# A change to a kernel

A Trainium2 kernel in raw Bass. Each change is traced through the code before it is run; then its result is given, and at the end why.

## The inputs

From the reference program:

~~~python
D_MODEL = 1024
BATCH = 1
SEQ = 2048
DEPTH = 1
CHUNK = 64
N_META = 16
HEAD_DIM = 64
A_HEADS = 8
A_KV_HEADS = 2
A_WINDOW = 128
A_WINDOW_CHUNKS = A_WINDOW // CHUNK
B_HEADS = 8
B_KV_RANK = 128
IDX_HEADS = 8
IDX_DIM = 64
TOPK_MAX = 256
B_Q_BLOCK = 64
D_FF = -(-8 * D_MODEL // (3 * 256)) * 256
DEEPNORM_ALPHA = (2 * DEPTH) ** 0.25
DEEPNORM_BETA = (8 * DEPTH) ** -0.25
A_Q = A_HEADS * HEAD_DIM
A_KV = A_KV_HEADS * HEAD_DIM
B_Q = B_HEADS * HEAD_DIM
IN_COLS = (A_Q, A_KV, A_KV, B_Q, B_KV_RANK, IDX_HEADS * IDX_DIM, IDX_DIM, IDX_HEADS, 2 * D_MODEL)
IN_WIDTH = sum(IN_COLS)
kernel_name = "hybrid_swa_sink_dsa_gated_deepnorm"
_drawn_inputs = setup_inputs
def setup_inputs(seed: int = 0) -> dict:
    key = jax.random.key(seed)
    ks = jax.random.split(key, 24)
    def nrm(k, shape, scale):
        return jax.random.normal(k, shape, jnp.float32) * scale
    beta = DEEPNORM_BETA
    return {
        "x": nrm(ks[0], (BATCH, SEQ, D_MODEL), 1.0),
        "meta_tokens": nrm(ks[1], (N_META, D_MODEL), 1.0),
        "ln0_g": 1.0 + nrm(ks[2], (D_MODEL,), 0.02),
        "ln0_b": nrm(ks[3], (D_MODEL,), 0.02),
        "w_in": nrm(ks[4], (DEPTH, D_MODEL, IN_WIDTH), D_MODEL ** -0.5),
        "b_gate": nrm(ks[5], (DEPTH, 2 * D_MODEL), 0.02),
        "kv_norm_g": 1.0 + nrm(ks[6], (DEPTH, B_KV_RANK), 0.02),
        "w_uk": nrm(ks[7], (DEPTH, B_HEADS, B_KV_RANK, HEAD_DIM), B_KV_RANK ** -0.5),
        "w_uv": nrm(ks[8], (DEPTH, B_HEADS, B_KV_RANK, HEAD_DIM), B_KV_RANK ** -0.5),
        "k_idx_g": 1.0 + nrm(ks[9], (DEPTH, IDX_DIM), 0.02),
        "k_idx_b": nrm(ks[10], (DEPTH, IDX_DIM), 0.02),
        "sinks": nrm(ks[11], (DEPTH, A_HEADS), 0.5),
        "w_o_a": nrm(ks[12], (DEPTH, A_Q, D_MODEL), A_Q ** -0.5 * beta),
        "w_o_b": nrm(ks[13], (DEPTH, B_Q, D_MODEL), B_Q ** -0.5 * beta),
        "w_out": nrm(ks[14], (DEPTH, D_MODEL, D_MODEL), D_MODEL ** -0.5 * beta),
        "ln1_g": 1.0 + nrm(ks[15], (DEPTH, D_MODEL), 0.02),
        "ln1_b": nrm(ks[16], (DEPTH, D_MODEL), 0.02),
        "w_ff_gate": nrm(ks[17], (DEPTH, D_MODEL, D_FF), D_MODEL ** -0.5),
        "w_ff_up": nrm(ks[18], (DEPTH, D_MODEL, D_FF), D_MODEL ** -0.5),
        "w_ff_down": nrm(ks[19], (DEPTH, D_FF, D_MODEL), D_FF ** -0.5 * beta),
        "ln2_g": 1.0 + nrm(ks[20], (DEPTH, D_MODEL), 0.02),
        "ln2_b": nrm(ks[21], (DEPTH, D_MODEL), 0.02),
    }
def setup_inputs(seed=0):
    import zlib
    import numpy as np
    out = dict(_drawn_inputs(seed))
    spreads = {}
    factors = {'meta_tokens': 8.0,
     'b_gate': 8.0,
     'kv_norm_g': 8.0,
     'k_idx_g': 5.134,
     'k_idx_b': 6.364,
     'sinks': 8.0,
     'ln1_g': 2.748,
     'ln1_b': 2.729,
     'ln2_g': 2.953,
     'ln2_b': 2.749}
    for name, (base, spread) in spreads.items():
        noise = np.random.default_rng([zlib.crc32(name.encode()), seed]).standard_normal(out[name].shape)
        drawn = base * np.exp(spread * noise) if base else spread * noise
        out[name] = __import__('jax').numpy.asarray(drawn.astype(out[name].dtype))
    for name, factor in factors.items():
        out[name] = (out[name] * factor).astype(out[name].dtype)
    return out
~~~

## The kernel

This version passes the check below. Parts that the changes do not touch are left out, as marked.

~~~python
from contextlib import ExitStack
import concourse.bass as bass
from concourse import mybir
ALU = mybir.AluOpType
ACT = mybir.ActivationFunctionType
AX = mybir.AxisListType.X
F32 = mybir.dt.float32
F32R = mybir.dt.float32r
I32 = mybir.dt.int32
BF16 = mybir.dt.bfloat16
P = 128
D = 1024
KT = D // P
SEQ = 2048
META = 16
L = SEQ + META
CHUNK = 64
# ... lines 18 to 22 left out
GROUP = 512
NG = SEQ // GROUP
TPG = GROUP // P
ALPHA = 2.0 ** 0.25
PAD = CHUNK
LP = L + PAD
BIG = 1e37
START = 1
# ... lines 31 to 45 left out
class Scope(ExitStack):
# ... lines 47 to 49 left out
    def sb(self, name, shape, dt=F32):
        return self.enter_context(self.nc.sbuf_tensor(f"{self.tag}_{name}", shape, dt))
    def ps(self, name, shape):
        return self.enter_context(self.nc.psum_tensor(f"{self.tag}_{name}", shape, F32))
    def sem(self, name):
        self.all_sems.append(self.enter_context(self.nc.semaphore(f"{self.tag}_{name}")))
        return self.all_sems[-1]
    def begin(self, sp):
        for sem in self.all_sems:
            sp.sem_inc(sem, START)
    def sems(self, name, n=2):
        return [self.sem(f"{name}{i}") for i in range(n)]
# ... lines 62 to 70 left out
def project(nc, x, meta_tokens, ln0_g, ln0_b, w_in, b_gate, h0, proj, v_nat):
    with Scope(nc, "pj") as s:
        h_hi, h_lo = s.sb("h_hi", [P, KT, L], F32R), s.sb("h_lo", [P, KT, L], F32R)
        ident = s.sb("ident", [P, P])
        zeros = s.sb("zeros", [P, PAD])
        half = s.sb("half", [P, 1])
        id_ready, zero_ready, zero_stored = s.sem("id_ready"), s.sem("zero_ready"), s.sem("zero_stored")
        with Scope(nc, "ln") as a:
# ... lines 79 to 87 left out
            x_loaded, x_free = a.sems("x_loaded"), a.sems("x_free")
            var_ready, rstd_ready = a.sem("var_ready"), a.sem("rstd_ready")
            h_ready, h_stored = a.sems("h_ready"), a.sems("h_stored")
            turned_ready, hi_ready, turned_free = a.sems("turned_ready"), a.sems("hi_ready"), a.sems("turned_free")
# ... lines 92 to 96 left out
            with nc.Block() as block:
                @block.sync
                def _(sp):
# ... lines 100 to 103 left out
                    def load(u, k, n, r):
                        sp.wait_ge(x_free[u], k + START)
                        src = meta_tokens if r is None else x[0, bass.ds(r, P), :]
# ... lines 107 to 109 left out
                    sp.dma_start(proj[R_KA:R_KA + P, 0:PAD], zeros[:, :]).then_inc(zero_stored, 16)
                    for half_cols in range(2):
                        sp.dma_start(v_nat[0:PAD, half_cols * 64:half_cols * 64 + 64], zeros[0:PAD, :]).then_inc(zero_stored, 16)
                    sp.wait_ge(zero_stored, 48 + START)
                @block.gpsimd
                def _(pool):
                    make_identity(nc, pool, ident, id_ready)
                    pool.memset(half[:, :], -0.5)
                    pool.memset(zeros[:, :], 0.0).then_inc(zero_ready, 1)
                    pool.drain()
                    def inverse_root(u, k, n, r):
                        pool.wait_ge(var_ready, 2 * k + u + 1 + START)
                        pool.tensor_tensor(rstd[u][0:n, :], var_eps[u][0:n, :], half[0:n, :], ALU.pow).then_inc(rstd_ready, 1)
                    tiles(pool, inverse_root)
                @block.vector
                def _(dve):
                    def statistics(u, k, n):
                        dve.wait_ge(x_loaded[u], 16 * (k + 1) + START)
                        for c in range(2):
                            dve.bn_stats(stats[u][0:n, c, :], xt[u][0:n, c * 512:c * 512 + 512])
                        dve.drain()
                        dve.bn_aggr(mean_var[u][0:n, :], stats[u][0:n, :, :])
                        dve.drain()
                        dve.tensor_scalar(var_eps[u][0:n, :], mean_var[u][0:n, 1:2], 1e-5, None, ALU.add).then_inc(var_ready, 1)
                        dve.wait_ge(turned_ready[u], k + START)
                        dve.wait_ge(h_stored[u], 16 * k + START)
                        dve.scalar_tensor_tensor(out=hb[u][0:n, :], in0=xt[u][0:n, :], scalar=mean_var[u][0:n, 0:1], in1=gain[0:n, :],
                                                 op0=ALU.subtract, op1=ALU.mult).then_inc(x_free[u], 1)
                    def low_part(u, k, n, col):
                        dve.wait_ge(hi_ready[u], k + 1 + START)
                        dve.tensor_tensor(h_lo[:, :, bass.ds(col, n)], turned[u][:, :, 0:n],
                                          f32(h_hi[:, :, bass.ds(col, n)]), ALU.subtract).then_inc(turned_free[u], 1)
                    def finish(u, k, n):
                        dve.drain()
                        dve.wait_ge(rstd_ready, 2 * k + u + 1 + START)
                        dve.scalar_tensor_tensor(out=hb[u][0:n, :], in0=hb[u][0:n, :], scalar=rstd[u][0:n, :], in1=shift[0:n, :],
                                                 op0=ALU.mult, op1=ALU.add).then_inc(h_ready[u], 1)
                    dve.wait_ge(gb_loaded, 32 + START)
                    statistics(0, 0, META)
                    finish(0, 0, META)
                    statistics(1, 0, P)
                    low_part(0, 0, META, 0)
                    finish(1, 0, P)
                    with dve.Fori(0, SEQ // P // 2 - 1) as i:
                        statistics(0, i + 1, P)
                        low_part(1, i, P, META + 2 * P * i)
                        finish(0, i + 1, P)
                        statistics(1, i + 1, P)
                        low_part(0, i + 1, P, META + 2 * P * i + P)
                        finish(1, i + 1, P)
                    last = SEQ // P // 2
                    statistics(0, last, P)
                    low_part(1, last - 1, P, L - 2 * P)
                    finish(0, last, P)
                    low_part(0, last, P, L - P)
                @block.tensor
                def _(pe):
                    pe.wait_ge(id_ready, 1 + START)
                    def turn(u, k, n, r):
                        pe.wait_ge(h_ready[u], k + 1 + START)
                        pe.wait_ge(turned_free[u], k + START)
                        for c in range(KT):
                            last = pe.transpose(turned[u][:, c, 0:n], hb[u][0:n, c * P:c * P + P], ident[0:n, 0:n])
                        last.then_inc(turned_ready[u], 1)
                    tiles(pe, turn)
                @block.scalar
                def _(act):
                    def high_part(u, k, n, r):
                        act.wait_ge(h_ready[u], k + 1 + START)
                        dst = h0[0:META, :] if r is None else h0[bass.ds(r + META, P), :]
                        act.dma_start(dst, hb[u][0:n, :]).then_inc(h_stored[u], 16)
                        act.wait_ge(turned_ready[u], k + 1 + START)
                        col = 0 if r is None else r + META
                        act.activation(h_hi[:, :, bass.ds(col, n)], turned[u][:, :, 0:n], ACT.Copy).then_inc(hi_ready[u], 1)
                    tiles(act, high_part)
                    act.wait_ge(h_stored[0], 16 * 9 + START)
                    act.wait_ge(h_stored[1], 16 * 8 + START)
        with Scope(nc, "in") as a:
            raw = [a.sb(f"raw{u}", [P, KT, P]) for u in range(2)]
            w_hi = [a.sb(f"w_hi{u}", [P, KT, P], F32R) for u in range(2)]
            w_lo = [a.sb(f"w_lo{u}", [P, KT, P], F32R) for u in range(2)]
            row = [a.sb(f"row{u}", [P, L]) for u in range(2)]
            bias = [a.sb(f"bias{u}", [P, 1]) for u in range(2)]
            acc = [a.ps(f"acc{g}", [P, GROUP]) for g in range(NG)]
            acc_meta = [a.ps(f"acc_meta{u}", [P, GROUP]) for u in range(2)]
# ... lines 195 to 201 stand in the diff
                def _(sp):
                    a.begin(sp)
                    def load(u, k, gates):
                        sp.wait_ge(lo_ready[u], k + START)
                        first = (2 * k + u) * P
                        if gates:
                            first = first - (R_GATE - GATE_COL)
                        sp.dma_start(raw[u][:, :, :], w_in[0].rearrange("(k p) c -> p k c", p=P)[:, :, bass.ds(first, P)]).then_inc(w_loaded[u], 16)
                        if gates:
# ... lines 211 to 219 stand in the diff
                        for u in range(2):
                            store(u, k)
                            load(u, k + 1, False)
                    with sp.Fori(half_plain - 1, half_all - 1) as k:
                        for u in range(2):
                            store(u, k)
                            load(u, k + 1, True)
# ... lines 227 to 233 stand in the diff
                def _(pool):
                    with pool.Fori(0, half_all) as k:
                        for u in range(2):
                            pool.wait_ge(hi_ready[u], k + 1 + START)
                            pool.tensor_tensor(w_lo[u][:, :, :], raw[u][:, :, :], f32(w_hi[u][:, :, :]), ALU.subtract).then_inc(lo_ready[u], 1)
                @block.scalar
                def _(act):
                    def high_part(u, k, gates):
                        loaded(act, u, k, gates)
# ... lines 243 to 258 stand in the diff
                    with act.Fori(0, half_plain - 1) as k:
                        high_part(1, k, False)
                        evacuate(0, k)
                        high_part(0, k + 1, False)
                        evacuate(1, k)
                    high_part(1, half_plain - 1, False)
                    evacuate(0, half_plain - 1)
                    high_part(0, half_plain, True)
                    evacuate(1, half_plain - 1)
                    with act.Fori(half_plain, half_all - 1) as k:
                        high_part(1, k, True)
                        gate(0, k)
                        high_part(0, k + 1, True)
                        gate(1, k)
                    high_part(1, half_all - 1, True)
                    gate(0, half_all - 1)
                    gate(1, half_all - 1)
                @block.vector
# ... lines 277 to 286 stand in the diff
                def _(pe):
                    with pe.Fori(0, half_all) as k:
                        for u in range(2):
                            pe.wait_ge(hi_ready[u], k + 1 + START)
                            pe.wait_ge(lo_ready[u], k + 1 + START)
                            for g in range(NG + 1):
                                pe.wait_ge(acc_free[g], 2 * k + u + START)
                                out = acc[g][:, :] if g < NG else acc_meta[u][:, 0:META]
                                c0, c1 = (META + g * GROUP, META + (g + 1) * GROUP) if g < NG else (0, META)
                                for c in range(KT):
                                    last = matmul3(pe, out, w_hi[u][:, c, :], w_lo[u][:, c, :], h_hi[:, c, c0:c1],
                                                   h_lo[:, c, c0:c1], c == 0, c == KT - 1)
                                last.then_inc(acc_ready[g] if g < NG else w_free[u], 1)
def prepare_keys(nc, proj, kv_norm_g, k_idx_g, k_idx_b, v_nat, keys):
    c_nat, c_hi, c_lo, ki_hi, ki_lo = keys
    with Scope(nc, "ky") as s:
        ident, half = s.sb("ident", [P, P]), s.sb("half", [P, 2])
        cg, kg, kb = s.sb("cg", [P, P]), s.sb("kg", [P, DH]), s.sb("kb", [P, DH])
        cin = [s.sb(f"cin{u}", [P, P]) for u in range(2)]
        kin = [s.sb(f"kin{u}", [DH, P]) for u in range(2)]
        vin = [s.sb(f"vin{u}", [P, P]) for u in range(2)]
        junk = s.sb("junk", [P, P])
        stats = [s.sb(f"stats{u}", [P, 6]) for u in range(2)]
        mean_var = [s.sb(f"mv{u}", [P, 2]) for u in range(2)]
        square = [s.sb(f"square{u}", [P, 1]) for u in range(2)]
        var_eps = [s.sb(f"ve{u}", [P, 2]) for u in range(2)]
        rstd = [s.sb(f"rstd{u}", [P, 2]) for u in range(2)]
        cn = [s.sb(f"cn{u}", [P, P]) for u in range(2)]
        kn = [s.sb(f"kn{u}", [P, 2, DH]) for u in range(2)]
        vn = [s.sb(f"vn{u}", [P, P]) for u in range(2)]
        nat = [s.ps(f"nat{u}", [P, 512]) for u in range(2)]
        nat_k = [s.ps(f"nat_k{u}", [P, 512]) for u in range(2)]
        back = [s.ps(f"back{u}", [P, 512]) for u in range(2)]
        const_ready, g_loaded = s.sem("const_ready"), s.sem("g_loaded")
        loaded, nat_ready, square_ready = s.sems("loaded"), s.sems("nat_ready"), s.sems("square_ready")
        var_ready, rstd_ready, norm_ready, copied = s.sems("var_ready"), s.sems("rstd_ready"), s.sems("norm_ready"), s.sems("copied")
        back_ready, hi_ready, lo_ready, v_stored = s.sems("back_ready"), s.sems("hi_ready"), s.sems("lo_ready"), s.sems("v_stored")
        def tiles(eng, step):
            with eng.Fori(0, L // P // 2) as i:
                for u in range(2):
                    step(u, i, P, (2 * i + u) * P)
            step(0, L // P // 2, L % P, L - L % P)
        with nc.Block() as block:
            @block.sync
            def _(sp):
                s.begin(sp)
                sp.dma_start(cg[:, :], kv_norm_g.to_broadcast([P, P])).then_inc(g_loaded, 16)
                sp.dma_start(kg[:, :], k_idx_g.to_broadcast([P, DH])).then_inc(g_loaded, 16)
                sp.dma_start(kb[:, :], k_idx_b.to_broadcast([P, DH])).then_inc(g_loaded, 16)
                def load(u, k, n, j):
                    sp.wait_ge(nat_ready[u], k + START)
                    for dst, row, rows in ((cin, R_CB, P), (kin, R_KI, DH), (vin, R_VA, P)):
                        sp.dma_start(dst[u][0:rows, 0:n], proj[row:row + rows, bass.ds(j + PAD, n)]).then_inc(loaded[u], 16)
                tiles(sp, load)
            @block.gpsimd
            def _(pool):
                pool.memset(half[:, :], -0.5)
                make_identity(nc, pool, ident, const_ready)
                pool.drain()
                def step(u, k, n, j):
                    pool.wait_ge(var_ready[u], k + 1 + START)
                    pool.tensor_tensor(rstd[u][0:n, :], var_eps[u][0:n, :], half[0:n, :], ALU.pow).then_inc(rstd_ready[u], 1)
                    pool.wait_ge(norm_ready[u], k + 1 + START)
                    pool.tensor_copy(c_nat[0:n, bass.ds(j, P)], cn[u][0:n, :]).then_inc(copied[u], 1)
                tiles(pool, step)
            @block.tensor
            def _(pe):
                pe.wait_ge(const_ready, 1 + START)
                def step(u, k, n, j):
                    pe.wait_ge(loaded[u], 48 * (k + 1) + START)
                    pe.wait_ge(norm_ready[u], k + START)
                    pe.transpose(nat[u][0:n, 0:P], cin[u][:, 0:n], ident[:, :])
                    pe.transpose(nat_k[u][0:n, 0:DH], kin[u][:, 0:n], ident[0:DH, 0:DH])
                    pe.transpose(nat[u][0:n, P:2 * P], vin[u][:, 0:n], ident[:, :]).then_inc(nat_ready[u], 1)
                    pe.wait_ge(norm_ready[u], k + 1 + START)
                    pe.wait_ge(lo_ready[u], k + START)
                    pe.transpose(back[u][:, 0:n], cn[u][0:n, :], ident[0:n, 0:n])
                    pe.transpose(back[u][:, P:P + n], kn[u][0:n, :, :].rearrange("p a d -> p (a d)"), ident[0:n, 0:n]).then_inc(back_ready[u], 1)
                tiles(pe, step)
            @block.scalar
            def _(act):
                def step(u, k, n, j):
# ... lines 369 to 373 left out
                    act.dma_start(v_nat[bass.ds(j + PAD, n), :], vn[u][0:n, :]).then_inc(v_stored[u], 16)
                    act.wait_ge(back_ready[u], k + 1 + START)
                    act.activation(c_hi[:, bass.ds(j, n)], back[u][:, 0:n], ACT.Copy)
                    act.activation(ki_hi[:, bass.ds(j, n)], back[u][:, P:P + n], ACT.Copy).then_inc(hi_ready[u], 1)
# ... lines 378 to 381 left out
            def _(dve):
                dve.wait_ge(g_loaded, 48 + START)
                def step(u, k, n, j):
# ... lines 385 to 404 left out
                    dve.tensor_tensor(c_lo[:, bass.ds(j, n)], back[u][:, 0:n], f32(c_hi[:, bass.ds(j, n)]), ALU.subtract)
                    dve.tensor_tensor(ki_lo[:, bass.ds(j, n)], back[u][:, P:P + n], f32(ki_hi[:, bass.ds(j, n)]), ALU.subtract).then_inc(lo_ready[u], 1)
                tiles(dve, step)
def attention(nc, proj, v_nat, w_uk, w_uv, sinks, attn, keys):
    c_nat, c_hi, c_lo, ki_hi, ki_lo = keys
    with Scope(nc, "at") as s:
# ... lines 411 to 464 left out
        cand_ready, count_ready, count_seen = s.sems("cand_ready", TPG - DVE_TILES), s.sems("count_ready", TPG - DVE_TILES), s.sem("count_seen")
        cand_ready, count_ready = dict(zip(ACT_TILES, cand_ready)), dict(zip(ACT_TILES, count_ready))
        wi_ready = s.sem("wi_ready")
        big_ready, big_free = s.sems("big_ready"), s.sems("big_free")
        turn_ready, turn_free = s.sems("turn_ready"), s.sems("turn_free")
        pt_free = s.sems("pt_free")
        rel_free = s.sems("rel_free")
# ... lines 472 to 477 left out
        class Part:
            def __init__(self, g, half):
                self.g, self.half = g, half
                self.real = GROUP * g + GROUP // 2 * (half + 1)
# ... lines 482 to 500 left out
        class Group:
            def __init__(self, g):
                self.g = g
                self.parts = [Part(g, half) for half in range(2)]
                self.seen = [max(META + GROUP * g + P * (j + 1), META + TOPK) for j in range(TPG)]
        groups = [Group(g) for g in range(NG)]
# ... lines 507 to 532 left out
        with nc.Block() as block:
            @block.sync
            def _(sp):
# ... lines 536 to 539 left out
                for half in range(2):
                    sp.dma_start(k_win[half * DH:half * DH + DH, :, 0:META],
                                 proj[R_KA:R_KA + P, PAD:PAD + META].rearrange("(k d) c -> d k c", d=DH)).then_inc(w_loaded, 16)
                sp.dma_start(v_win[0:META, 0, :], v_nat[PAD:PAD + META, :]).then_inc(w_loaded, 16)
                def load_index(grp, t):
                    sp.wait_ge(qi_done, t + START)
                    cols = bass.ds(t * P + (PAD + META), P)
                    for half in range(2):
                        sp.dma_start(qi[half * DH:half * DH + DH, :, :],
                                     proj[R_QI:R_QI + 512, cols].rearrange("(h d) c -> d h c", d=DH)).then_inc(qi_loaded, 16)
                    sp.dma_start(wi[:, :], proj[R_WI:R_WI + HEADS, cols]).then_inc(qi_loaded, 16)
                def load(grp, t):
                    sp.wait_ge(win_done, t + START)
                    q0 = t * P + (PAD + META)
                    w0 = t * P + META
                    cols = bass.ds(q0, P)
                    win = bass.ds(w0, WIN)
                    sp.dma_start(qa[:, :, :], proj[R_QA:R_QA + 512, cols].rearrange("(j p) c -> p j c", p=P)).then_inc(q_loaded, 16)
                    sp.dma_start(qb[:, :, :], proj[R_QB:R_QB + 512, cols].rearrange("(j p) c -> p j c", p=P)).then_inc(q_loaded, 16)
                    for half in range(2):
                        sp.dma_start(k_win[half * DH:half * DH + DH, :, META:WA],
                                     proj[R_KA:R_KA + P, win].rearrange("(k d) c -> d k c", d=DH)).then_inc(q_loaded, 16)
                    sp.dma_start(v_win[META:WH, 0, :], v_nat[bass.ds(w0, WH - META), :]).then_inc(q_loaded, 16)
                    sp.dma_start(v_win[:, 1, :], v_nat[bass.ds(w0 + (WH - META), WH), :]).then_inc(q_loaded, 16)
# ... lines 564 to 566 left out
            def _(pool):
# ... lines 568 to 595 left out
                def judge(j, n):
                    pool.wait_ge(count_ready[j], n + 1 + START)
                    pool.sem_inc(count_seen, 1)
# ... lines 599 to 601 left out
                def next_power(j, scales):
# ... lines 603 to 611 left out
                    pool.sem_inc(cand_ready[j], 1)
# ... lines 613 to 618 left out
                def select(grp):
# ... lines 620 to 624 left out
                    for j in ACT_TILES:
                        pool.sem_inc(cand_ready[j], 1)
# ... lines 627 to 640 left out
                    for j in ACT_TILES:
                        pool.sem_inc(cand_ready[j], 1)
# ... lines 643 to 660 left out
            def _(pe):
# ... lines 662 to 668 left out
                def index(grp, t):
# ... lines 670 to 689 left out
                    pe.sem_inc(qi_done, 1)
                def attend(grp, t):
# ... lines 692 to 743 left out
                    def weigh(item):
                        u, k = grp.use("turn", item)
                        v, _ = grp.use("pt", item)
# ... lines 747 to 762 left out
                        if item == ("window", 3):
                            pe.drain()
                            pe.sem_inc(misc_ready, 1)
                            pe.sem_inc(win_done, 1)
# ... lines 767 to 797 left out
            def _(act):
# ... lines 799 to 803 left out
                def index(grp, t):
# ... lines 805 to 813 left out
                    act.sem_inc(relm_ready, 1)
                    act.sem_inc(misc_free, 1)
# ... lines 816 to 828 left out
                def attend(grp, t):
# ... lines 830 to 846 left out
                    def evacuate(item):
# ... lines 848 to 850 left out
                        rows, count = four[0][1], len(four)
                        act.wait_ge(turn_ready[u], k + 1 + START)
                        act.wait_ge(pt_free[v], kv + START)
                        act.activation(p_t[v][0:rows, 0:count, :], turn[u][0:rows, 0:count * P].rearrange("p (m q) -> p m q", m=count),
# ... lines 855 to 859 left out
                    def evacuate_product(branch, use_misc):
# ... lines 861 to 863 left out
                        act.sem_inc(raw_ready, 1)
                        act.sem_inc(misc_free, 1)
                    def store(branch):
# ... lines 867 to 871 left out
                        act.dma_start(attn[branch * 512:branch * 512 + 512, bass.ds(t * P, P)].rearrange("(j p) c -> p j c", p=P),
# ... lines 873 to 892 left out
            def _(dve):
# ... lines 894 to 910 left out
                dve.sem_inc(const_ready, 1)
                def index(grp, t):
                    w = grp.width
                    nb = len(grp.blocks)
                    def dst(a, b):
                        return score[:, bass.ds(grp.i + TPG // 2 * grp.half, 1), a:b].rearrange("p a c -> p (a c)")
# ... lines 917 to 922 left out
                    for h in range(HEADS):
# ... lines 924 to 932 left out
                        for b, (a0, wb) in enumerate(grp.blocks):
                            u, k = grp.use("big", h * nb + b)
                            v, _ = grp.use("rel", h * nb + b)
# ... lines 936 to 938 left out
                    dve.sem_inc(wi_ready, 1)
                def select(grp):
# ... lines 941 to 955 left out
                    dve.sem_inc(flipped, 1)
# ... lines 957 to 1035 left out
                def attend(grp, t):
# ... lines 1037 to 1040 left out
                    dve.scalar_tensor_tensor(out=dist[:, 0:w], in0=query_key[:, 0:w], scalar=t_col[:, :],
                                             in1=score[:, bass.ds(grp.i + TPG // 2 * grp.half, 1), 0:w].rearrange("p a c -> p (a c)"), op0=ALU.add, op1=ALU.max)
# ... lines 1043 to 1057 left out
                    def latent(h):
# ... lines 1059 to 1066 left out
                        for b, (a0, wb) in enumerate(grp.blocks):
                            u, k = grp.use("big", ("logits", h, b))
                            dve.wait_ge(big_ready[u], k + 1 + START)
                            dve.sem_inc(logits_seen, 1)
# ... lines 1071 to 1098 left out
def mix_and_ffn(nc, proj, attn, h0, w_o_a, w_o_b, w_out, ln1_g, ln1_b, w_gate, w_up, w_down, ln2_g, ln2_b, out):
    with Scope(nc, "ff") as s:
# ... lines 1101 to 1105 left out
        att = s.sb("att", [P, KT, GROUP])
        h1_hi, h1_lo = s.sb("h1_hi", [P, KT, GROUP], F32R), s.sb("h1_lo", [P, KT, GROUP], F32R)
        f_hi, f_lo = s.sb("f_hi", [P, FT, GROUP], F32R), s.sb("f_lo", [P, FT, GROUP], F32R)
        gates = [s.sb(f"gates{u}", [P, 2, GROUP]) for u in range(2)]
        part_a, part_b, mixed = s.sb("part_a", [P, GROUP]), s.sb("part_b", [P, GROUP]), s.sb("mixed", [P, GROUP])
# ... lines 1111 to 1113 left out
        bank = s.ps("bank", [P, 8, GROUP])
        const_ready, ln_loaded = s.sem("const_ready"), s.sem("ln_loaded")
        w_loaded, hi_ready, lo_ready, w_used = s.sems("w_loaded"), s.sems("hi_ready"), s.sems("lo_ready"), s.sems("w_used")
        att_loaded, att_hi, att_lo, h0_loaded = s.sem("att_loaded"), s.sem("att_hi"), s.sem("att_lo"), s.sem("h0_loaded")
        gates_loaded, gates_used = s.sems("gates_loaded"), s.sems("gates_used")
        mix_ready, mix_hi, mix_lo = s.sem("mix_ready"), s.sem("mix_hi"), s.sem("mix_lo")
        pair_free = s.sems("pair_free", TPG)
# ... lines 1121 to 1123 left out
        silu_ready, feat_ready, feat_hi, feat_lo = s.sem("silu_ready"), s.sems("feat_ready"), s.sem("feat_hi"), s.sem("feat_lo")
# ... lines 1125 to 1129 left out
        def piece(tile, k):
            return tile[:, bass.ds(k, 1), :].rearrange("p a c -> p (a c)")
        with nc.Block() as block:
            @block.sync
            def _(sp):
# ... lines 1135 to 1137 left out
                cols = lambda w, c: w.rearrange("(k p) c -> p k c", p=P)[:, :, bass.ds(c * P, P)]
                rows = lambda w, c: w[bass.ds(c * P, P), :]
                as_k = lambda t: t[:, :].rearrange("p (k c) -> p k c", c=P)
                def load_att(g):
                    sp.wait_ge(att_lo, KT * g + START)
                    sp.dma_start(att[:, :, :], attn.rearrange("(k p) c -> p k c", p=P)[:, :, bass.ds(g * GROUP, GROUP)]).then_inc(att_loaded, 16)
                def group(g, more):
# ... lines 1145 to 1148 left out
                    with sp.Fori(0, 4) as i:
                        for u in range(2):
# ... lines 1151 to 1153 left out
                            for b in range(2):
                                sp.dma_start(gates[u][:, b, :], proj[bass.ds(c * P + R_GATE + b * D, P), bass.ds(g * GROUP + PAD + META, GROUP)]).then_inc(gates_loaded[u], 16)
                    for u in range(2):
                        chunk(u, M, [(raw[u][:, :], rows(w_out, u))])
                    sp.wait_ge(out_stored, 16 * TPG * g + START)
                    sp.dma_start(resid[:, :, :], h0[bass.ds(g * GROUP + META, GROUP), :].rearrange("(a p) d -> p a d", p=P)).then_inc(h0_loaded, 16)
                    with sp.Fori(1, 4) as i:
                        for u in range(2):
                            chunk(u, M + i, [(raw[u][:, :], rows(w_out, 2 * i + u))])
# ... lines 1163 to 1167 left out
                    with sp.Fori(0, FT // 2) as i:
                        for u in range(2):
                            chunk(u, Z + i, [(raw[u][:, :], rows(w_down, 2 * i + u))])
                load_att(0)
                with sp.Fori(0, NG - 1) as g:
                    group(g, True)
                group(NG - 1, False)
            @block.gpsimd
            def _(pool):
# ... lines 1177 to 1213 left out
                with pool.Fori(0, NG - 1) as g:
                    group(g, True)
                group(NG - 1, False)
            @block.scalar
            def _(act):
# ... lines 1219 to 1235 left out
                def group(g, more):
# ... lines 1237 to 1243 left out
                    with act.Fori(0, TPG) as a:
                        for b in range(2):
                            act.wait_ge(h1_turned, 2 * TPG * g + 2 * a + b + 1 + START)
                            act.activation(h1_hi[:, 4 * b:4 * b + 4, bass.ds(a * P, P)],
                                           bank[:, bass.ds(2 * a + b, 1), :].rearrange("p e (k c) -> p (e k) c", c=P), ACT.Copy).then_inc(h1_hi_ready, 1)
# ... lines 1249 to 1276 left out
                    with act.Fori(0, TPG) as a:
                        act.wait_ge(h2_ready, TPG * g + a + 1 + START)
                        act.dma_start(out[0, bass.ds(g * GROUP + a * P, P), :], piece(resid, a)).then_inc(out_stored, 16)
# ... lines 1280 to 1283 left out
                with act.Fori(0, NG - 1) as g:
                    group(g, True)
                group(NG - 1, False)
                act.wait_ge(out_stored, 16 * TPG * NG + START)
            @block.vector
            def _(dve):
                dve.wait_ge(ln_loaded, 64 + START)
                def mix(g, u, i):
# ... lines 1292 to 1297 left out
                    dve.sem_inc(gates_used[u], 1)
                    dve.sem_inc(pair_free[u], 1)
# ... lines 1300 to 1303 left out
                def group(g, more):
# ... lines 1305 to 1346 left out
                    with dve.Fori(0, TPG) as a:
                        for b in range(2):
                            dve.wait_ge(h1_hi_ready, 2 * TPG * g + 2 * a + b + 1 + START)
                            dve.tensor_tensor(h1_lo[:, 4 * b:4 * b + 4, bass.ds(a * P, P)],
                                              bank[:, bass.ds(2 * a + b, 1), :].rearrange("p e (k c) -> p (e k) c", c=P),
                                              f32(h1_hi[:, 4 * b:4 * b + 4, bass.ds(a * P, P)]), ALU.subtract).then_inc(h1_lo_ready, 1)
# ... lines 1353 to 1364 left out
                with dve.Fori(0, NG - 1) as g:
                    group(g, True)
                group(NG - 1, False)
            @block.tensor
            def _(pe):
                pe.wait_ge(const_ready, 1 + START)
                with pe.Fori(0, NG) as g:
# ... lines 1372 to 1425 left out
def build(nc, x, meta_tokens, ln0_g, ln0_b, w_in, b_gate, kv_norm_g, w_uk, w_uv, k_idx_g, k_idx_b, sinks, w_o_a, w_o_b,
          w_out, ln1_g, ln1_b, w_ff_gate, w_ff_up, w_ff_down, ln2_g, ln2_b, out, phases=4):
    h0 = nc.dram_tensor("h0", (L, D), F32, kind="Internal").ap()
    proj = nc.dram_tensor("proj", (4096, LP), F32, kind="Internal").ap()
    v_nat = nc.dram_tensor("v_nat", (LP, P), F32, kind="Internal").ap()
    attn = nc.dram_tensor("attn", (D, SEQ), F32, kind="Internal").ap()
    project(nc, x, meta_tokens, ln0_g, ln0_b, w_in, b_gate, h0, proj, v_nat)
    if phases > 1:
        with Scope(nc, "keys") as s:
            keys = (s.sb("c_nat", [P, 17 * P]), s.sb("c_hi", [P, L], F32R), s.sb("c_lo", [P, L], F32R),
                    s.sb("ki_hi", [P, L], F32R), s.sb("ki_lo", [P, L], F32R))
            prepare_keys(nc, proj, kv_norm_g, k_idx_g, k_idx_b, v_nat, keys)
            if phases > 2:
                attention(nc, proj, v_nat, w_uk, w_uv, sinks, attn, keys)
    if phases > 3:
        mix_and_ffn(nc, proj, attn, h0, w_o_a[0], w_o_b[0], w_out[0], ln1_g, ln1_b, w_ff_gate[0], w_ff_up[0], w_ff_down[0],
# ... lines 1442 to 1458 left out
~~~

## The check

Each version is built for the chip and then run in the instruction-level simulator with its race detector on. The run must end, and the outputs must be finite and agree with the reference within bounds. A version can fail by a data race, a semaphore race, a deadlock, NaN or inf, wrong values, a read of memory that it has not written, or a refusal by the build. The simulator fills memory that was never written with NaN and refuses most reads of bytes that still belong to an earlier tile. The race detector takes semaphore waits and drains, with what follows from them, as order. Queue order serves between TensorE's matmuls and transposes, except in the row-tile case below; on another engine it does not order a compute instruction's write after an earlier compute instruction's read, whatever the distance. It also counts as data races, when nothing orders them, two engines on one PSUM bank and 32-partition quadrant, reads included; two matmuls from different row tiles of one tiling mode into one bank and quadrant; and two Pool instructions in which different Q7 cores both read or both write the same 16 partitions, the cores being counted from each operand's start partition. A wait on an engine's compute instruction covers its earlier compute instructions. Most reads of SBUF or PSUM bytes last written under another tensor's name are refused, padding included.

## Change 1, to the kernel above

~~~diff
--- before.py
+++ after.py
@@ -195,7 +195,7 @@
             w_loaded, hi_ready, lo_ready, w_free = a.sems("w_loaded"), a.sems("hi_ready"), a.sems("lo_ready"), a.sems("w_free")
             acc_ready = a.sems("acc_ready", NG)
             acc_free = a.sems("acc_free", NG + 1)
-            stored = a.sems("stored")
+            stored = [a.sems(f"stored{u}_", NG + 1) for u in range(2)]
             half_plain, half_all = SPLIT_CHUNKS // 2, SPLIT_CHUNKS
             with nc.Block() as block:
                 @block.sync
@@ -211,9 +211,13 @@
                             sp.wait_ge(acc_free[NG], 2 * k + u - 1 + START)
                             sp.dma_start(bias[u][:, :], b_gate[0].rearrange("(a b) -> a b", b=1)[bass.ds((2 * k + u) * P - R_GATE, P), :]).then_inc(w_loaded[u], 16)
                     def store(u, k):
-                        for n in range(NG + 1):
+                        rows = bass.ds((2 * k + u) * P, P)
+                        for n in range(NG):
+                            c0 = META + n * GROUP
                             sp.wait_ge(acc_free[n], 2 * k + u + 1 + START)
-                        sp.dma_start(proj[bass.ds((2 * k + u) * P, P), PAD:LP], row[u][:, :]).then_inc(stored[u], 16)
+                            sp.dma_start(proj[rows, PAD + c0:PAD + c0 + GROUP], row[u][:, c0:c0 + GROUP]).then_inc(stored[u][n], 16)
+                        sp.wait_ge(acc_free[NG], 2 * k + u + 1 + START)
+                        sp.dma_start(proj[rows, PAD:PAD + META], row[u][:, 0:META]).then_inc(stored[u][NG], 16)
                     load(0, 0, False)
                     load(1, 0, False)
                     with sp.Fori(0, half_plain - 1) as k:
@@ -227,7 +231,8 @@
                     for u in range(2):
                         store(u, half_all - 1)
                     for u in range(2):
-                        sp.wait_ge(stored[u], 16 * half_all + START)
+                        for n in range(NG + 1):
+                            sp.wait_ge(stored[u][n], 16 * half_all + START)
                 def loaded(eng, u, k, gates):
                     eng.wait_ge(w_loaded[u], (32 * (k + 1) - 16 * half_plain if gates else 16 * (k + 1)) + START)
                 @block.gpsimd
@@ -243,16 +248,17 @@
                         act.wait_ge(w_free[u], k + START)
                         act.activation(w_hi[u][:, :, :], raw[u][:, :, :], ACT.Copy).then_inc(hi_ready[u], 1)
                     def evacuate(u, k):
-                        act.wait_ge(stored[u], 16 * k + START)
                         for g in (1, 3):
+                            act.wait_ge(stored[u][g], 16 * k + START)
                             act.wait_ge(acc_ready[g], 2 * k + u + 1 + START)
                             act.activation(row[u][:, META + g * GROUP:META + (g + 1) * GROUP], acc[g][:, :], ACT.Copy).then_inc(acc_free[g], 1)
                     def gate(u, k):
-                        act.wait_ge(stored[u], 16 * k + START)
                         for g in range(NG):
+                            act.wait_ge(stored[u][g], 16 * k + START)
                             act.wait_ge(acc_ready[g], 2 * k + u + 1 + START)
                             act.activation(row[u][:, META + g * GROUP:META + (g + 1) * GROUP], acc[g][:, :], ACT.Sigmoid,
                                            bias=bias[u][:, :]).then_inc(acc_free[g], 1)
+                        act.wait_ge(stored[u][NG], 16 * k + START)
                         act.wait_ge(w_free[u], k + 1 + START)
                         act.activation(row[u][:, 0:META], acc_meta[u][:, 0:META], ACT.Sigmoid, bias=bias[u][:, :]).then_inc(acc_free[NG], 1)
                     high_part(0, 0, False)
@@ -277,10 +283,11 @@
                 def _(dve):
                     with dve.Fori(0, half_plain) as k:
                         for u in range(2):
-                            dve.wait_ge(stored[u], 16 * k + START)
                             for g in (0, 2):
+                                dve.wait_ge(stored[u][g], 16 * k + START)
                                 dve.wait_ge(acc_ready[g], 2 * k + u + 1 + START)
                                 dve.tensor_copy(row[u][:, META + g * GROUP:META + (g + 1) * GROUP], acc[g][:, :]).then_inc(acc_free[g], 1)
+                            dve.wait_ge(stored[u][NG], 16 * k + START)
                             dve.wait_ge(w_free[u], k + 1 + START)
                             dve.tensor_copy(row[u][:, 0:META], acc_meta[u][:, 0:META]).then_inc(acc_free[NG], 1)
                 @block.tensor
~~~

### Trace

1. Hunks in order.
- H1: `stored` goes from two semaphores to `stored[u][n]`, two lists of `NG + 1` = 5, named `stored0_0` to `stored1_4`.
- H2: `store` issues five DMAs instead of one, each after its own `acc_free[n]` wait. It touches `row[u]`, `proj` and `stored[u][n]`.
- H3: the closing waits of the sync engine cover all ten semaphores.
- H4: `evacuate` waits on `stored[u][g]` for g = 1, 3. `gate` waits on `stored[u][g]` for g = 0..3, and on `stored[u][NG]` before the meta piece.
- H5: the vector loop waits on `stored[u][g]` for g = 0, 2, and on `stored[u][NG]` before its meta copy.

2. Semaphore names and start values. `a.sems(name, n)` calls `self.sem(f"{name}{i}")`, which appends to `all_sems`. The ten are made before `with nc.Block()`, and `a.begin(sp)` then adds START = 1 to each, so all ten begin at 1. The scope now holds w_loaded 2, hi_ready 2, lo_ready 2, w_free 2, acc_ready 4, acc_free 5 and stored 10, which is 27. The outer scope adds the three printed ones. The Trainium skill's overview gives 256 semaphores per core; 30 is below the 256 on the core, of which some are reserved. The names are distinct.

3. Coverage of `proj`. NG = 2048/512 = 4. Pieces n = 0..3 start at c0 = 16, 528, 1040, 1552 and end at 528, 1040, 1552, 2064. With 0:16 they make 0:2064 = L. In `proj` the columns are 64+c0, so 80:592, 592:1104, 1104:1616, 1616:2128, and 64:80 for the meta piece. LP = 2064 + 64 = 2128. There is no gap, overlap or overrun. Source and destination shapes are [128, 512] and [128, 16], both F32, so no cast arises on the sync queue. The last dim is contiguous on both sides: 2048-byte or 64-byte runs, 128 of them per DMA, far below the descriptor limit.

4. Does each DMA read only finished bytes? In a plain chunk, piece 0 is written by `dve.tensor_copy(row[u][:, META + g * GROUP:...` with `.then_inc(acc_free[g], 1)`, and the store waits `acc_free[n]` at `2 * k + u + 1 + START`. For u=0, k=0 that is 2: START plus one increment. For u=1, k=0 it is 3. For u=0, k=5 it is 12, eleven increments, chunk index 10 being the eleventh. Pieces 1 and 3 get the same count from the scalar engine, and the meta piece gets it from the vector engine on `acc_free[NG]`. Each DMA is therefore preceded by a wait on the one writer of its columns.

5. Can a later chunk overwrite a piece still being read by a DMA? At k=0 the writers wait for START only, and the row is new. At k=1, u=0, the vector engine waits `stored[0][0]` at 17 before its copy; 17 is START plus the full 16 of the store for k=0. The scalar engine waits `stored[0][1]` and `stored[0][3]` at 17. For k=5 the value is 81, five whole stores. The meta copy has its own wait on `stored[u][NG]`. Every written range is guarded by the semaphore whose DMA reads exactly that range: 1 and 3 in `evacuate`, 0, 2 and NG in the vector loop, all five in `gate`.

6. Could two DMAs in flight share one semaphore, so that partial increments meet a wait? The store of piece n for (u, k+1) needs `acc_free[n]` from its writer, and that writer first waited `stored[u][n]` at 16(k+1)+1. The second DMA cannot be issued until the first has given its full 16. One DMA per semaphore is in flight, which meets the warning that only the full count means landed. The u=0 and u=1 stores have separate lists.

7. Change of writer at the plain/gate border. Row pieces 0, 2 and meta pass from the vector engine (k = half_plain-1) to the scalar engine (k = half_plain). `gate` waits `stored[u][0]` at 16*half_plain+1, which needs the DMA for the last plain k, and that DMA waited for the vector copy. The same chain holds for 2 and NG. For `acc_free[0]` the increments change engine: the first gate increment needs `acc_ready[0]` for that chunk, whose matmuls waited `acc_free[g]` at `2 * k + u + START`, all vector increments. The increments stay ordered.

8. Waits lost by the narrowing. Formerly a vector wait on `stored[u]` also implied that all five pieces of the previous chunk were evacuated. Does something lean on that? PSUM `acc[g]` is held by `pe.wait_ge(acc_free[g], 2 * k + u + START)` and `acc_ready[g]`; `acc_meta[u]` by `w_free[u]` at k+1 and `acc_free[NG]`. Neither uses `stored`. `w_hi[u]` is rewritten after `w_free[u]` and after `loaded`, whose load followed `lo_ready[u]`. `raw[u]` is reloaded after `lo_ready[u]` at k. None of these needs the old wait.

9. Bias. The load waits `acc_free[NG]` at `2 * k + u - 1 + START`. For chunk (u, k) that counts through chunk (u, k-1), and in `gate` the meta activation with that increment is still the last reader of `bias[u]`. The moved `stored[u][NG]` wait stands before this activation and does not alter the order. A wait on it covers the earlier four.

10. Deadlock. `store` performs the same five `acc_free` waits in the same order as before, but issues DMAs between them; those DMAs need nothing further. Scalar order in the loop is `high_part(1,k)`, `evacuate(0,k)`, `high_part(0,k+1)`, `evacuate(1,k)`. `high_part(0,k+1)` needs `load(0,k+1)`, issued after `store(0,k)`, which needs `evacuate(0,k)` (already past) and the vector chunk (0,k), which does not depend on that high part. At k=1 `evacuate(0,1)` needs store (0,0), issued before `load(0,1)`. In `gate`, the `stored` wait of piece g needs only the previous store of that piece, long queued. No wait is stronger than before, so no new cycle forms.

11. End of the phase. Each `stored[u][n]` gets 16 per k for k = 0..half_all-1, from the two store loops and the final `store(u, half_all - 1)`. The closing waits ask 16*half_all+1 of all ten, so `proj` is complete before the next block. The zero columns 0:PAD and the new writes from column 64 up do not meet. SPLIT_CHUNKS is in the lines left out, but the counts agree for any value.

12. Weighing. No fault was found. The riskiest new access is the vector meta copy into `row[u][:, 0:META]`, which now has its own DMA reader; `dve.wait_ge(stored[u][NG], 16 * k + START)` closes it, and the border to `gate` is closed by its own `stored[u][NG]` wait. The forecast is a pass.

Verdict before the run: it passes the check (chance of passing: 93 in 100).

### Result

The version passed the check. It also gave the right result on a Trainium2 chip.

## Why change 1 passed

A near version failed with a semaphore race:

~~~text
SemaphoreRace: DVE (I-866) waits for semaphore $137 in_stored0 >= 33, which can be met by SP (I-427) (incremented it to 33) and also by SP (I-477) (incremented it to 49): on hardware the wait may pass after either.
~~~

From that version to this one (the hunks that bear on the fault; one other is left out):

~~~diff
--- before.py
+++ after.py
@@ -196,5 +196,5 @@
             acc_ready = a.sems("acc_ready", NG)
             acc_free = a.sems("acc_free", NG + 1)
-            stored = a.sems("stored", NG + 1)
+            stored = [a.sems(f"stored{u}_", NG + 1) for u in range(2)]
             half_plain, half_all = SPLIT_CHUNKS // 2, SPLIT_CHUNKS
             with nc.Block() as block:
@@ -202,6 +202,4 @@
                 def _(sp):
                     a.begin(sp)
-                    for n in range(NG + 1):
-                        sp.sem_inc(stored[n], 16)
                     def load(u, k, gates):
                         sp.wait_ge(lo_ready[u], k + START)
@@ -218,7 +216,7 @@
                             c0 = META + n * GROUP
                             sp.wait_ge(acc_free[n], 2 * k + u + 1 + START)
-                            sp.dma_start(proj[rows, PAD + c0:PAD + c0 + GROUP], row[u][:, c0:c0 + GROUP]).then_inc(stored[n], 16)
+                            sp.dma_start(proj[rows, PAD + c0:PAD + c0 + GROUP], row[u][:, c0:c0 + GROUP]).then_inc(stored[u][n], 16)
                         sp.wait_ge(acc_free[NG], 2 * k + u + 1 + START)
-                        sp.dma_start(proj[rows, PAD:PAD + META], row[u][:, 0:META]).then_inc(stored[NG], 16)
+                        sp.dma_start(proj[rows, PAD:PAD + META], row[u][:, 0:META]).then_inc(stored[u][NG], 16)
                     load(0, 0, False)
                     load(1, 0, False)
@@ -251,14 +250,14 @@
                     def evacuate(u, k):
                         for g in (1, 3):
-                            act.wait_ge(stored[g], 16 * (2 * k + u) + START)
+                            act.wait_ge(stored[u][g], 16 * k + START)
                             act.wait_ge(acc_ready[g], 2 * k + u + 1 + START)
                             act.activation(row[u][:, META + g * GROUP:META + (g + 1) * GROUP], acc[g][:, :], ACT.Copy).then_inc(acc_free[g], 1)
                     def gate(u, k):
                         for g in range(NG):
-                            act.wait_ge(stored[g], 16 * (2 * k + u) + START)
+                            act.wait_ge(stored[u][g], 16 * k + START)
                             act.wait_ge(acc_ready[g], 2 * k + u + 1 + START)
                             act.activation(row[u][:, META + g * GROUP:META + (g + 1) * GROUP], acc[g][:, :], ACT.Sigmoid,
                                            bias=bias[u][:, :]).then_inc(acc_free[g], 1)
-                        act.wait_ge(stored[NG], 16 * (2 * k + u) + START)
+                        act.wait_ge(stored[u][NG], 16 * k + START)
                         act.wait_ge(w_free[u], k + 1 + START)
                         act.activation(row[u][:, 0:META], acc_meta[u][:, 0:META], ACT.Sigmoid, bias=bias[u][:, :]).then_inc(acc_free[NG], 1)
@@ -286,8 +285,8 @@
                         for u in range(2):
                             for g in (0, 2):
-                                dve.wait_ge(stored[g], 16 * (2 * k + u) + START)
+                                dve.wait_ge(stored[u][g], 16 * k + START)
                                 dve.wait_ge(acc_ready[g], 2 * k + u + 1 + START)
                                 dve.tensor_copy(row[u][:, META + g * GROUP:META + (g + 1) * GROUP], acc[g][:, :]).then_inc(acc_free[g], 1)
-                            dve.wait_ge(stored[NG], 16 * (2 * k + u) + START)
+                            dve.wait_ge(stored[u][NG], 16 * k + START)
                             dve.wait_ge(w_free[u], k + 1 + START)
                             dve.tensor_copy(row[u][:, 0:META], acc_meta[u][:, 0:META]).then_inc(acc_free[NG], 1)
~~~

The easiest place to break is the completion count. Stores for `row[0]` and `row[1]` can be in flight together, because the rule for reuse only makes a writer of `row[u]` wait for the previous store of the same `u`.

The near version kept one semaphore per piece for both rows. It started at START plus the added 16, so 17. Its writer for u=0, k=1 waited for `16 * (2 * k + u) + START` = 33. The store of chunk 0 takes the count to 33 and that of chunk 1 to 49. The message names exactly those: `in_stored0 >= 33`, met by I-427 (to 33) or I-477 (to 49). They are likely the piece-0 stores of `row[0]` and `row[1]`.

The Trainium skill's DMA page gives the chip side: up to 16 engines finish independently, so a later DMA's early increments can fill the count before the earlier one has landed. The copy into `row[0]` could then overwrite bytes still being read.

Here `stored[u][n]` separates the rows. The next store on it follows `acc_free[n]`, whose writer first waited for `16 * k + START` on that same semaphore, so only one DMA per semaphore is ever in flight. The same wait guards exactly the columns that this DMA reads.

The trace in hindsight. The forecast was right. Step 6 decided it: it asked whether two DMAs in flight could share one semaphore and closed this through the writer's own wait, adding that u=0 and u=1 "have separate lists". That is the very point on which the near version failed. Step 5 closed the overwrite of `row[u]`. Step 12 named the vector meta copy as the riskiest access rather than the split by `u`, but its closing line holds. The result settles the change of writer in step 7 and the deadlock question in step 10. Step 11 noted that `SPLIT_CHUNKS` is left out and did not depend on it.

To carry over. When one store is split into pieces from alternating buffers and a wait asks for one store's count rather than the total of those in flight, check for each completion semaphore that the next DMA on it cannot be issued until a wait has seen the previous one's full 16; a semaphore shared by both buffers whose stores can be in flight together then fails this even when its totals add up.
